# A change to a kernel

A Trainium2 kernel in raw Bass. Each change is traced through the code before it is run; then its result is given, and at the end why.

## The inputs

From the reference program:

~~~python
D_MODEL = 1024
BATCH = 1
SEQ = 512
DEPTH = 2
GRID_W = 64
HEAD_DIM = 64
QBLK = 128
EPS = 1e-6
NEG_INF = -1e30
ROPE_THETA = 10000.0
A_HEADS = 4
A_WIN_R = 8
A_WIN_C = 16
A_COL_BLK = 16
A_KEY_COLS = 32
B_HEADS = 4
B_KV_HEADS = 2
B_WINDOW = 128
T5_BUCKETS = 32
T5_MAX_DIST = 128
C_HEADS = 4
C_KV_HEADS = 2
D_HEADS = 4
D_Q_LORA = 256
D_KV_LORA = 128
D_NOPE = 64
D_ROPE = 32
D_V = 64
N_BRANCH = 4
BRANCH_W = 256
D_FF = ((8 * D_MODEL + 3 * 256 - 1) // (3 * 256)) * 256
A_W = A_HEADS * HEAD_DIM
B_QW = B_HEADS * HEAD_DIM
B_KVW = B_KV_HEADS * HEAD_DIM
C_QW = C_HEADS * HEAD_DIM
C_KVW = C_KV_HEADS * HEAD_DIM
IN_SPLITS = (A_W, A_W, A_W, B_QW, B_KVW, B_KVW, C_QW, C_KVW, C_KVW,
             D_Q_LORA, D_KV_LORA, D_ROPE, N_BRANCH * D_MODEL)
IN_WIDTH = sum(IN_SPLITS)
kernel_name = 'hybrid_gated_encoder_block'
_drawn_inputs = setup_inputs
def setup_inputs(seed: int = 0) -> dict:
    key = jax.random.key(seed)
    ks = jax.random.split(key, 20)
    f32 = jnp.float32
    def nrm(k, shape, scale):
        return jax.random.normal(k, shape, f32) * scale
    def gain(k, shape):
        return 1.0 + 0.05 * jax.random.normal(k, shape, f32)
    return {
        'x': nrm(ks[0], (BATCH, SEQ, D_MODEL), 1.0),
        'w_in': nrm(ks[1], (DEPTH, D_MODEL, IN_WIDTH), D_MODEL ** -0.5),
        'a_rpb': nrm(ks[2], (DEPTH, A_HEADS, 2 * A_WIN_R - 1, 2 * A_WIN_C - 1), 0.5),
        'b_sink': nrm(ks[3], (DEPTH, B_HEADS), 1.0),
        't5_bias': nrm(ks[4], (T5_BUCKETS, B_HEADS), 0.5),
        'c_q_norm': gain(ks[5], (DEPTH, HEAD_DIM)),
        'c_k_norm': gain(ks[6], (DEPTH, HEAD_DIM)),
        'd_q_norm': gain(ks[7], (DEPTH, D_Q_LORA)),
        'd_kv_norm': gain(ks[8], (DEPTH, D_KV_LORA)),
        'd_w_q_up': nrm(ks[9], (DEPTH, D_Q_LORA, D_HEADS * (D_NOPE + D_ROPE)), D_Q_LORA ** -0.5),
        'd_w_kv_up': nrm(ks[10], (DEPTH, D_KV_LORA, D_HEADS * (D_NOPE + D_V)), D_KV_LORA ** -0.5),
        'w_branch': nrm(ks[11], (DEPTH, N_BRANCH, BRANCH_W, D_MODEL), BRANCH_W ** -0.5),
        'w_out': nrm(ks[12], (DEPTH, D_MODEL, D_MODEL), D_MODEL ** -0.5),
        'ln_pre_mix': gain(ks[13], (DEPTH, D_MODEL)),
        'ln_post_mix': gain(ks[14], (DEPTH, D_MODEL)),
        'ln_pre_ffn': gain(ks[15], (DEPTH, D_MODEL)),
        'ln_post_ffn': gain(ks[16], (DEPTH, D_MODEL)),
        'ffn_w_gu': nrm(ks[17], (DEPTH, D_MODEL, 2 * D_FF), D_MODEL ** -0.5),
        'ffn_w_down': nrm(ks[18], (DEPTH, D_FF, D_MODEL), D_FF ** -0.5),
    }
def setup_inputs(seed=0):
    import zlib
    import numpy as np
    out = dict(_drawn_inputs(seed))
    spreads = {}
    factors = {'b_sink': 8.0, 'c_q_norm': 3.47, 'c_k_norm': 3.959, 'd_q_norm': 2.903}
    for name, (base, spread) in spreads.items():
        noise = np.random.default_rng([zlib.crc32(name.encode()), seed]).standard_normal(out[name].shape)
        drawn = base * np.exp(spread * noise) if base else spread * noise
        out[name] = __import__('jax').numpy.asarray(drawn.astype(out[name].dtype))
    for name, factor in factors.items():
        out[name] = (out[name] * factor).astype(out[name].dtype)
    return out
~~~

## The kernel

This version passes the check below. Parts that the changes do not touch are left out, as marked.

~~~python
from contextlib import ExitStack
import numpy as np
import concourse.bass as bass
from concourse import mybir
ALU = mybir.AluOpType
ACT = mybir.ActivationFunctionType
AX = mybir.AxisListType
F32 = mybir.dt.float32
F32R = mybir.dt.float32r
I32 = mybir.dt.int32
P = 128
DM = 1024
KD = DM // P
S = 512
NT = S // P
L = 2
# ... lines 17 to 26 left out
N_LAT = W_IN_AT["gates"] - W_IN_AT["Dlat"]
# ... lines 28 to 38 left out
PIECES += [(f"out{j}", 2048) for j in range(N_OUT)] + [(f"gu{j}", 2048) for j in range(N_GU)]
PIECES += [(f"down{d}{h}", 1408) for d in range(KD) for h in range(2)]
# ... lines 41 to 46 stand in the diff
    MAIN += [("gate", _b, j) for j in range(EARLY * (_b == "A"), KD)]
    MAIN += [("gate", "A", j) for j in range(EARLY * (_b == "D"))] + [("y", _b, j) for j in range(KD)]
MAIN_AT = {n: i for i, n in enumerate(MAIN)}
# ... lines 50 to 59 left out
WORK_AT = {n: i for i, n in enumerate(WORK)}
N_WORK = len(WORK)
TURN = [("stat", "pre_mix"), ("spread", "pre_mix")]
for _b in BR:
    TURN += dict(D=[("latent", c) for c in range(3)] + [(x, h) for h in range(4) for x in ("Dq", "Dk")],
                 B=["Bv0", "Bv1"], C=[("C", c) for c in range(3)]).get(_b, [])
    TURN += [("prob", _b, h, k) for h in range(4) for k in range(NT)]
for _n in ("post_mix", "pre_ffn", "post_ffn"):
# ... lines 68 to 78 stand in the diff
    SPLIT += dict(D=[("latent", c) for c in range(3)] + [("V", "D", t) for t in range(NT)]
                  + [(x, h) for h in range(4) for x in ("Dq", "Dk")],
# ... lines 81 to 89 left out
SPLIT_AT = {n: i for i, n in enumerate(SPLIT)}
N_SPLIT = len(SPLIT)
# ... lines 92 to 98 left out
def gate_points(b):
    start = BR.index(b) * BRANCH_STEPS + EARLY * STEPS * (b == "A")
    end = (BR.index(b) + 1) * BRANCH_STEPS + EARLY * STEPS * (b == "D")
    heads, last = dict(D=((4, 4, 4, 11, 4, 3, 2, 4, 0), (4, 4, 3, 8, 4, 2, 2, 3, 4)),
# ... lines 103 to 116 left out
    before, now = GATE_POINTS[b][point:point + 2]
# ... lines 118 to 140 left out
def at(l, per_layer, n):
    return l * per_layer + n
def view(ap, dims):
    return bass.AP(tensor=ap.tensor, offset=ap.offset, ap=[list(ap.ap[0])] + [list(d) for d in dims])
def program(nc, stream, x_in, const_in, params_in, rpb_in, t5_in, hot_in, out):
# ... lines 146 to 149 left out
    base = (nc.sbuf_base + 31) // 32 * 32
    def sb(name, shape, dt, offset):
        size = 4 * int(np.prod(shape[1:]))
        assert base + offset + size <= nc.sbuf_usable_end, (name, base + offset + size)
        return nc.alloc_sbuf_tensor_at(name, shape, dt, offset=base + offset)
    K = 1024
    x = sb("x", [P, KD, S], F32, 0)
    h_hi = sb("h_hi", [P, KD, S], F32R, 16 * K)
    h_lo = sb("h_lo", [P, KD, S], F32R, 32 * K)
    raw = sb("raw", [P, 2, 2048], F32, 48 * K)
    w_hi = sb("w_hi", [P, 2, 2048], F32R, 64 * K)
    w_lo = sb("w_lo", [P, 2, 2048], F32R, 80 * K)
    Z = 96 * K
# ... lines 163 to 172 left out
    qa_hi, qa_lo = (sb(f"qa_{n}", [P, 2, S], F32R, QT + o * K) for n, o in (("hi", 0), ("lo", 4)))
    ka_hi, ka_lo = (sb(f"ka_{n}", [P, 2, S], F32R, KT + o * K) for n, o in (("hi", 0), ("lo", 4)))
    qd_hi, qd_lo = (sb(f"qd_{n}", [P, 4, S], F32R, QT + o * K) for n, o in (("hi", 0), ("lo", 8)))
    kd_hi, kd_lo = (sb(f"kd_{n}", [P, 4, S], F32R, KT + o * K) for n, o in (("hi", 0), ("lo", 8)))
# ... lines 177 to 206 left out
        return dict(sq=sb(f"sq_{name}", [P, 2, S], F32, offset), sum=sb(f"sum_{name}", [P, S], F32, offset + 4 * K))
    norm_z, norm_h = scratch("z", Z + 16 * K), scratch("h", 32 * K)
    norm_f = dict(sq=sb("sq_f", [P, KD, S], F32, Z + 40 * K), sum=sb("sum_f", [P, S], F32, Z + 56 * K))
    scratch_of = dict(pre_mix=norm_f, post_mix=norm_z, pre_ffn=norm_f, post_ffn=norm_h)
    kept_h = sb("kept_h", [P, KD, S], F32, 16 * K)
    kept_m = sb("kept_m", [P, KD, S], F32, Z)
    kept_of = dict(post_mix=kept_m, post_ffn=kept_h)
    def c(name):
        return const[:, CONST[name][0]:CONST[name][1]]
    def param(name, j=0, n=1):
        a = PARAMS[name][0] + j
        return params[:, a:a + n]
    ident, mean = c("ident"), c("mean")
    negmax, sums, recip, esink, maxima = (tiny[:, 4 * i:4 * i + 4] for i in range(5))
    r_in, r_out, r_tmp = tiny[:, 0:24], tiny[:, 24:48], tiny[:, 48:72]
    r_token = tiny[:, 72:76]
# ... lines 223 to 226 left out
    with ExitStack() as ctx:
        def psum(name):
            return ctx.enter_context(nc.psum_tensor(name, [P, 512], F32))
        def sem(name):
            return ctx.enter_context(nc.semaphore(name))
        main = [psum(f"main{i}") for i in range(2)]
        work = [psum(f"work{i}") for i in range(3)]
# ... lines 234 to 239 stand in the diff
        piece_in = [sem(f"piece_in{i}") for i in range(2)]
        piece_hi = sem("piece_hi")
        piece_split = sem("piece_split")
# ... lines 243 to 245 left out
        turn_done = sem("turn_done")
        pv_done = sem("pv_done")
        hi_done = sem("hi_done")
        lo_done = sem("lo_done")
# ... lines 250 to 257 left out
        squared = sem("squared")
        kept_done = sem("kept_done")
        recip_done = sem("recip_done")
        params_in_place = sem("params_in_place")
# ... lines 262 to 265 left out
        feature_done = sem("feature_done")
        gate_scaled = sem("gate_scaled")
# ... lines 268 to 274 stand in the diff
        ffn_gate = sem("ffn_gate")
        ffn_up = sem("ffn_up")
# ... lines 277 to 294 left out
        def _(sp):
            def load(l, n, slot, size):
                sp.wait_ge(piece_split, l * NP_ + n + 1)
                src = stream[bass.ds(l * NP_ + n, 1), :, 0:size].rearrange("a p c -> (a p) c")
                sp.dma_start(raw[:, slot, 0:size], src).then_inc(piece_in[slot], 16)
            for l in range(0, L):
                for n in range(4):
                    load(l, n, n % 2, PIECES[n][1])
                    if n == 0:
                        sp.wait_ge(kept_done, at(l, 2 * KD, 2))
                        sp.dma_start(params[:, :], params_in[bass.ds(l, 1), :, :].rearrange("a p c -> (a p) c")).then_inc(params_in_place, 16)
                for i in range(2, DOWN0 // 2):
                    for s in range(2):
                        load(l, 2 * i + s, s, 2048)
# ... lines 309 to 334 stand in the diff
            def free_after(l, n):
# ... lines 336 to 347 left out
            for l in range(0, L):
# ... lines 349 to 357 stand in the diff
                for n in (DOWN0, DOWN0 + 1):
                    split(l, n, n % 2, KH * P, (main_done, at(l, N_MAIN, (n - OUT0) * 2 + WOUT0 - 2 + 1)))
# ... lines 360 to 366 stand in the diff
        def _(pe):
            pe.sem_inc(main_done, 1)
            pe.wait_ge(t5_loaded, 32)
            pe.matmul(work[0][0:4, :], t5[:, :], hot[:, :], start=True, stop=True).then_inc(t5_mm, 1)
            pe.wait_ge(t5_copied, 1)
            def three(dst, a_hi, a_lo, b_hi, b_lo, first, last, **kw):
                pe.matmul(dst, a_hi, b_hi, start=first, stop=False, **kw)
                pe.matmul(dst, a_hi, b_lo, start=False, stop=False, **kw)
                return pe.matmul(dst, a_lo, b_hi, start=False, stop=last, **kw)
            def wait_piece(l, n):
                pe.wait_ge(piece_split, at(l, NP_, n + 3))
            def wait_split(l, name):
                pe.wait_ge(lo_done, at(l, N_SPLIT, SPLIT_AT[name] + 1))
# ... lines 380 to 404 left out
            def wait_turn(l, t):
                p = t - 2
                if p < 0:
                    return
                n = TURN[p]
                if n[0] == "stat":
                    pe.wait_ge(factor_done, at(l, 4, NORMS.index(n[1]) + 1))
                elif n[1] == "pre_ffn":
                    pe.wait_ge(ffn_up, at(l, KF, KF + 2))
                elif n == ("spread", "pre_mix"):
                    pe.wait_ge(mix_factor, at(l, 1, 1))
                elif n[0] == "spread":
                    pe.wait_ge(scaled, at(l, 2 * KD, KD))
                elif n in ("Bv0", "Bv1"):
                    wait_split(l, ("V", "B", 2 * int(n[2]) + 1))
                else:
                    wait_split(l, n)
            def mean_square(l, name):
                sc, t = scratch_of[name], TURN_AT[("stat", name)]
                wait_turn(l, t)
                def tile(sq, first, last):
                    for tt in range(NT):
# ... lines 427 to 443 stand in the diff
                pe.wait_ge(factor_done, at(l, 4, NORMS.index(name) + 1))
                for tt in range(NT):
                    mm = pe.matmul(turn[t % 2][:, P * tt:P * tt + P], view(r_out[:, tt:], [[0, P]]), ident, start=True, stop=True)
                mm.then_inc(turn_done, 1)
            def gate_steps(l, b, point):
                for s in range(*GATE_POINTS[b][point:point + 2]):
# ... lines 450 to 456 left out
                    slot = PIECE[f"gate{of}{j // 2}"] % 2
                    col = 256 * k + P * (j % 2)
                    w = (w_lo if which == 2 else w_hi)[:, slot, col:col + P]
                    mm = pe.matmul(main[m % 2][:, :], w, (h_lo if which == 1 else h_hi)[:, k, :],
# ... lines 461 to 463 left out
            def by_feature(l, name, n, col, width):
                w = WORK_AT[name]
                wait_work(l, w)
                for k in range(KD):
                    a = width * k + col
                    mm = three(work[w % 3][:, :], w_hi[:, n % 2, a:a + P], w_lo[:, n % 2, a:a + P],
                               h_hi[:, k, :], h_lo[:, k, :], k == 0, k == KD - 1)
                mm.then_inc(work_done, 1)
            def by_token(l, name, n, tiles, col, cols, width):
                w = WORK_AT[name]
                wait_work(l, w)
                for i, t in enumerate(tiles):
                    dst = work[w % 3][:, i * cols:(i + 1) * cols]
                    for k in range(KD):
                        a = width * k + col
                        mm = three(dst, h_hi[:, k, P * t:P * t + P], h_lo[:, k, P * t:P * t + P],
                                   w_hi[:, n % 2, a:a + cols], w_lo[:, n % 2, a:a + cols], k == 0, k == KD - 1)
                mm.then_inc(work_done, 1)
            def turn_tiles(l, name, sources, rows=P):
                t = TURN_AT[name]
                wait_turn(l, t)
                for i, src in enumerate(sources):
                    mm = pe.transpose(turn[t % 2][0:rows, P * i:P * i + P], src, ident)
# ... lines 487 to 497 left out
            def head(l, b, h):
# ... lines 499 to 507 left out
                def turn_prob(k):
# ... lines 509 to 512 left out
                    for q in qs:
                        a = P * (k - window(b, q)[0])
                        mm = pe.transpose(turn[t % 2][:, P * q:P * q + P], prob[:, q, a:a + P], ident)
                    mm.then_inc(turn_done, 1)
                def values(k):
# ... lines 518 to 524 left out
                    mm = three(pv[:, a:z], v_hi[:, k, j, v], v_lo[:, k, j, v], pt_hi[:, k % 2, a:z],
# ... lines 526 to 543 left out
            def branch_out(l, b):
                n = PIECE[f"branch{b}"]
                wait_piece(l, n)
                for d in range(KD):
                    m = MAIN_AT[("y", b, d)]
                    wait_main(l, m)
                    for k in range(2):
# ... lines 551 to 553 left out
                        mm = three(main[m % 2][:, :], w_hi[:, n % 2, a:a + P], w_lo[:, n % 2, a:a + P],
                                   o_hi[:, k, :], o_lo[:, k, :], k == 0, k == 1)
                    mm.then_inc(main_done, 1)
            for l in range(0, L):
                for t in range(3):
                    wait_work(l, WORK_AT[f"Dlat{t}"])
                for k in range(KD):
                    if k % 4 == 0:
                        wait_piece(l, PIECE[f"Dlat{k // 4}"])
                    wait_split(l, ("h", "pre_mix", k))
                    a, slot = N_LAT * (k % 4), k // 4
                    for t in range(NT):
                        mm = three((work[t] if t < 3 else pv)[:, 0:N_LAT],
                                   h_hi[:, k, P * t:P * t + P], h_lo[:, k, P * t:P * t + P],
                                   w_hi[:, slot, a:a + N_LAT], w_lo[:, slot, a:a + N_LAT], k == 0, k == KD - 1)
                        if k == KD - 1:
# ... lines 570 to 577 stand in the diff
                for j in range(3):
                    pe.wait_ge(latents, at(l, 4, 1 if j < 2 else 2))
# ... lines 580 to 583 left out
                for t in range(NT):
                    w = WORK_AT[f"Dq{t}"]
                    wait_work(l, w)
                    for j in range(2):
                        if t == 0:
                            wait_split(l, ("latent", j))
                        mm = three(work[w % 3][:, 0:384], lat_hi[:, j, P * t:P * t + P], lat_lo[:, j, P * t:P * t + P],
                                   w_hi[:, n % 2, 384 * j:384 * j + 384], w_lo[:, n % 2, 384 * j:384 * j + 384], j == 0, j == 1)
                    mm.then_inc(work_done, 1)
# ... lines 593 to 651 left out
                for i in range(0, 2):
                    for s in range(2):
                        pe.wait_ge(piece_split, l * NP_ + 2 * i + (OUT0 + s + 3))
                        for j in range(2):
# ... lines 656 to 659 left out
                            for k in range(KD):
# ... lines 661 to 663 left out
                                mm = three(main[m % 2][:, :], w_hi[:, s, a:a + P], w_lo[:, s, a:a + P],
                                           h_hi[:, k, :], h_lo[:, k, :], k == 0, k == KD - 1)
                            mm.then_inc(main_done, 1)
                mean_square(l, "post_mix")
                spread(l, "post_mix")
                def gate_up(i, s, js, ks=range(KD), first=False):
                    for j in js if ks[0] == 0 else ():
                        pe.wait_ge(ffn_up if j else ffn_scaled, l * KF + 2 * i + s + 1)
                    for k in ks:
                        if first:
                            wait_split(l, ("h", "pre_ffn", k))
                        for j in js:
                            a = 256 * k + P * j
                            mm = three(ffn_bank[s][j][:, :], w_hi[:, s, a:a + P], w_lo[:, s, a:a + P],
                                       h_hi[:, k, :], h_lo[:, k, :], k == 0, k == KD - 1)
# ... lines 679 to 692 stand in the diff
                        gate_up(i, s, (0,))
                        gate_up(i, s, (1,))
                for i in range(0, KD // 2):
                    for d in range(2):
                        pe.wait_ge(ffn_up if d else ffn_scaled, at(l, KF, KF + 2))
                        pe.wait_ge(kept_done, l * 2 * KD + 2 * i + KD + d + 1)
                        for s in range(2):
                            pe.wait_ge(piece_split, l * NP_ + 4 * i + (DOWN0 + 2 * d + s + 3))
                            for k in range(KH):
# ... lines 702 to 704 left out
                                mm = three(main[d][:, :], w_hi[:, s, P * k:P * k + P], w_lo[:, s, P * k:P * k + P],
                                           act_hi[:, kk, :], act_lo[:, kk, :], kk == 0, kk == KF - 1)
                            mm.then_inc(main_done if s else down_half, 1)
# ... lines 708 to 710 left out
        def _(act):
            splits = iter(SPLIT[:ACT0] * L)
            def hi(l, name, dst, src, scale=1.0):
                assert next(splits) == name
                act.activation(dst, src, ACT.Copy, scale=scale).then_inc(hi_done, 1)
            def wait_turn_done(l, name):
                act.wait_ge(turn_done, at(l, N_TURN, TURN_AT[name] + 1))
            def wait_work_done(l, name):
                act.wait_ge(work_done, at(l, N_WORK, WORK_AT[name] + 1))
            copies = iter(COPY * L)
            def copy(l, name, dst, src):
                assert next(copies) == name
                act.activation(dst, src, ACT.Copy).then_inc(copied, 1)
            def keep(l, name):
                i, sc, kept = NORMS.index(name), scratch_of[name], kept_of[name]
                m0 = WOUT0 if name == "post_mix" else DOWNM0
# ... lines 727 to 751 stand in the diff
                    act.activation(gates_of[of][:, j, :], gates_of[of][:, j, :], ACT.Tanh, scale=0.5).then_inc(tanh_done, 1)
            def value_parts(l, b, t, src, scale=1.0):
                hi(l, ("V", b, t), value_place(v_hi, b, t), src, scale)
            def head(l, b, h):
                q0 = 16 * BR.index(b) + 4 * h
# ... lines 757 to 773 left out
                if h % 2:
                    act.wait_ge(pv_done, at(l, 9, 1 + 2 * BR.index(b) + h // 2 + 1))
# ... lines 776 to 780 left out
            act.sem_inc(kept_done, 2)
# ... lines 782 to 785 left out
            act.dma_start(const[:, :], const_in).then_inc(loaded, 16)
            act.wait_ge(t5_copied, 1)
            act.dma_start(t5_first, t5_row[:, :]).then_inc(t5_sem, 16)
            for l in range(0, L):
# ... lines 790 to 796 stand in the diff
                act.wait_ge(pv_done, at(l, 9, 1))
                banks = work + [pv]
                for t in range(NT):
                    r = r_token[:, t:t + 1]
                    act.activation(d_sq[:, t, 0:QL], banks[t][:, 0:QL], ACT.Square, scale=r, accum_out=r_in[:, t:t + 1])
                    e = act.activation(d_sq[:, t, QL:384], banks[t][:, QL:384], ACT.Square, scale=r, accum_out=r_in[:, NT + t:NT + t + 1])
                e.then_inc(lat_squared, 1)
                for t in range(NT):
                    assert next(copies) == f"Dlat{t}"
                    act.activation(d_tm[:, t, :], banks[t][:, 0:N_LAT], ACT.Copy, scale=r_token[:, t:t + 1]).then_inc(copied, 1)
# ... lines 807 to 874 left out
                for j in range(3):
                    wait_turn_done(l, ("C", j))
                    src = turn[TURN_AT[("C", j)] % 2][:, :]
                    if j < 2:
                        hi(l, ("C", j), qa_hi[:, j, :], src, HD ** -0.5)
                    else:
                        hi(l, ("C", j), ka_hi[:, 0, :], src)
# ... lines 882 to 885 left out
                for d in range(KD):
# ... lines 887 to 893 stand in the diff
                        act.activation(ffn_t[:, s, :], ffn_g[:, s, :], ACT.Tanh, scale=0.5).then_inc(ffn_tanh, 1)
                        act.wait_ge(ffn_full, l * KF + 2 * i + s + 1)
                        act.sem_inc(waited, 1)
                        act.activation(act_hi[:, bass.ds(2 * i + s, 1), :].rearrange("p a s -> p (a s)"), ffn_g[:, s, :],
                                       ACT.Copy).then_inc(hi_done, 1)
                keep(l, "post_ffn")
        @block.vector
# ... lines 901 to 907 stand in the diff
            def step(l, ins):
# ... lines 909 to 911 left out
            splits = iter(SPLIT[:ACT0] * L)
            def lo(l, name, dst, src, part, scale=None, after=None):
                assert next(splits) == name
                dve.wait_ge(hi_done, at(l, N_SPLIT, SPLIT_AT[after or name] + 1))
                if scale is None:
                    dve.tensor_tensor(dst, src, part.bitcast(F32), ALU.subtract).then_inc(lo_done, 1)
                else:
                    dve.scalar_tensor_tensor(out=dst, in0=src, scalar=scale, in1=part.bitcast(F32),
                                             op0=ALU.mult, op1=ALU.subtract).then_inc(lo_done, 1)
            def feature_tile(l, name, in_order=False):
# ... lines 922 to 926 left out
                dve.tensor_tensor(dst, src, factors, ALU.mult).then_inc(feature_done, 1)
            def gate_scale(l, b, point):
                for of, j in gate_tiles(b, point):
                    if j == 0 and of in BR[2:]:
                        dve.wait_ge(y_used, at(l, 4 * KD, KD * BR.index(of)))
                    m = MAIN_AT[("gate", of, j)]
                    dve.wait_ge(main_done, at(l, N_MAIN, m + 2))
                    dve.tensor_tensor(gates_of[of][:, j, :], main[m % 2][:, :], r_all[:, :], ALU.mult).then_inc(gate_scaled, 1)
# ... lines 935 to 959 stand in the diff
                step(l, dve.tensor_scalar(r_in[:, 0:NT], turn[t % 2][:, 0:NT], EPS, None, ALU.add))
                root(l, NT, factor_done)
                if keep is not None:
                    dve.wait_ge(factor_done, at(l, 4, 1))
                    dve.tensor_copy(keep, r_out[:, 0:NT]).then_inc(token_ready, 1)
# ... lines 965 to 985 stand in the diff
                last = t if b == "D" else t | 1
                lo(l, ("V", b, t), value_place(v_lo, b, t), src, value_place(v_hi, b, t), scale, after=("V", b, last))
            def norm_and_rotate(l, g0, n, gain):
# ... lines 989 to 991 left out
                step(l, dve.tensor_tensor(squares.rearrange("p (t d) -> p t d", t=NT), x, x, ALU.mult))
# ... lines 993 to 1016 left out
            def head(l, b, h):
# ... lines 1018 to 1057 left out
                if h % 2:
                    j = h // 2
                    dst, src, part = o_lo[:, j, :], pv[:, :], o_hi[:, j, :]
                    if b == "B":
                        dst, src, part = in_blocks(dst), in_sequence(src), in_blocks(part)
                    lo(l, ("o", b, j), dst, src, part)
                gate_scale(l, b, gate_point(b, h, 8))
            def gate_outputs(l, b):
                def merged_lo(d):
                    lo(l, ("merged", d), h_lo[:, d, :], merged[:, d, :], h_hi[:, d, :], 0.5)
                for d in range(KD):
                    m = MAIN_AT[("y", b, d)]
                    dve.wait_ge(main_done, at(l, N_MAIN, m + 2))
                    dve.wait_ge(tanh_done, at(l, 4 * KD, KD * BR.index(b) + d + 1))
                    dst = merged[:, d, :] if b == BR[0] else yt[:, d % 2, :]
                    if b != BR[0] and d >= 2:
                        dve.wait_ge(merged_done, at(l, 3 * KD, KD * (BR.index(b) - 1) + d - 1))
                    dve.scalar_tensor_tensor(out=dst, in0=gates_of[b][:, d, :], scalar=1.0, in1=main[m % 2][:, :],
                                             op0=ALU.add, op1=ALU.mult).then_inc(y_used, 1)
                    if b != BR[0]:
                        dve.wait_ge(y_used, at(l, 4 * KD, KD * BR.index(b) + d + 1))
                        dve.tensor_tensor(merged[:, d, :], merged[:, d, :], yt[:, d % 2, :], ALU.add).then_inc(merged_done, 1)
                    if b == BR[-1] and d >= KD - AHEAD:
                        merged_lo(d - (KD - AHEAD))
                for d in range(AHEAD, KD) if b == BR[-1] else ():
# ... lines 1083 to 1090 stand in the diff
                dve.tensor_scalar(r_in[:, 0:NT], r_in[:, 0:NT], 1.0 / QL, EPS, ALU.mult, ALU.add)
                step(l, dve.tensor_scalar(r_in[:, NT:2 * NT], r_in[:, NT:2 * NT], 1.0 / KVL, EPS, ALU.mult, ALU.add))
                root(l, 2 * NT)
                dve.tensor_copy(r_all[:, :], factor(l, "pre_mix")).then_inc(mix_factor, 1)
                dve.wait_ge(copied, at(l, N_COPY, COPY_AT["Dlat3"] + 1))
                for i, (lo_c, hi_c) in enumerate(((0, QL), (QL, QL + KVL))):
                    dve.tensor_tensor(d_tm[:, :, lo_c:hi_c], d_tm[:, :, lo_c:hi_c],
                                      view(r_out[:, NT * i:], [[1, NT], [0, hi_c - lo_c]]), ALU.mult).then_inc(latents, 1)
# ... lines 1099 to 1178 left out
                for j in range(3):
                    src = turn[TURN_AT[("C", j)] % 2][:, :]
                    if j < 2:
                        lo(l, ("C", j), qa_lo[:, j, :], src, qa_hi[:, j, :], HD ** -0.5)
                    else:
                        lo(l, ("C", j), ka_lo[:, 0, :], src, ka_hi[:, 0, :])
                for j in range(1, 4):
                    gate_scale(l, "C", j)
                for h in range(4):
# ... lines 1188 to 1200 stand in the diff
                for i in range(0, KF // 2):
                    for s in range(2):
# ... lines 1203 to 1205 left out
                        dve.wait_ge(lo_done, l * N_SPLIT + 2 * i + (ACT0 + s - 1))
                        dve.tensor_tensor(ffn_g[:, s, :], gate_bank[:, :], r_ffn[:, :], ALU.mult).then_inc(ffn_scaled, 1)
                        dve.wait_ge(ffn_tanh, n + 1)
                        dve.scalar_tensor_tensor(out=ffn_g[:, s, :], in0=ffn_t[:, s, :], scalar=1.0, in1=ffn_g[:, s, :],
                                                 op0=ALU.add, op1=ALU.mult).then_inc(ffn_gate, 1)
                        dve.wait_ge(ffn_gate, n + 1)
                        dve.wait_ge(main_done, l * N_MAIN + 4 * i + (GUM0 + 2 * s + 3))
                        dve.tensor_tensor(ffn_t[:, s, :], up_bank[:, :], r_ffn[:, :], ALU.mult).then_inc(ffn_up, 1)
                        dve.wait_ge(ffn_up, n + 3)
                        dve.scalar_tensor_tensor(out=ffn_g[:, s, :], in0=ffn_g[:, s, :], scalar=0.5, in1=ffn_t[:, s, :],
                                                 op0=ALU.mult, op1=ALU.mult).then_inc(ffn_full, 1)
                        dve.wait_ge(hi_done, l * N_SPLIT + 2 * i + (ACT0 + s + 1))
                        j = bass.ds(2 * i + s, 1)
# ... lines 1219 to 1228 stand in the diff
        k, n = w.shape
        return w.reshape(k // P, P, n).transpose(1, 0, 2).reshape(P, -1)
    def order(heads):
        return heads.reshape(4, HD, -1)[[0, 2, 1, 3]].reshape(4 * HD, -1)
    stream = np.zeros((L, NP_, P, 2048), np.float32)
    for l in range(L):
        for n, (name, size) in enumerate(PIECES):
# ... lines 1236 to 1332 left out
~~~

## The check

Each version is built for the chip and then run in the instruction-level simulator with its race detector on. The run must end, and the outputs must be finite and agree with the reference within bounds. A version can fail by a data race, a semaphore race, a deadlock, NaN or inf, wrong values, a read of memory that it has not written, or a refusal by the build. The simulator fills memory that was never written with NaN and refuses most reads of bytes that still belong to an earlier tile.

## Change 1, to the kernel above

~~~diff
--- before.py
+++ after.py
@@ -41,6 +41,7 @@
 NP_ = len(PIECES)
 PIECE = {name: n for n, (name, _) in enumerate(PIECES)}
 KH = KF // 2
+QUARTERS = 4
 EARLY = 2
 MAIN = []
 for _b in BR:
@@ -68,11 +69,9 @@
     TURN += [("stat", _n), ("spread", _n)]
 TURN_AT = {n: i for i, n in enumerate(TURN)}
 N_TURN = len(TURN)
-MIX_DVE, FFN_DVE = 3, 5
-N_X = MIX_DVE + KD
-LAG = 2
+LAST_DVE = 5
 AHEAD = 3
-X0 = KD - FFN_DVE
+N_SUM = 2 * (KD - 1)
 NORMS = ["pre_mix", "post_mix", "pre_ffn", "post_ffn"]
 SPLIT = [("h", "pre_mix", d) for d in range(KD)]
 for _b in BR:
@@ -234,6 +233,7 @@
         turn = [psum(f"turn{i}") for i in range(2)]
         pv = psum("pv")
         ffn_bank = [main, work[:2]]
+        x_bank = [work[2], pv]
         t5_loaded = sem("t5_loaded")
         loaded = sem("loaded")
         x_loaded = [sem(f"x_loaded{i}") for i in range(KD // 2)]
@@ -268,7 +268,8 @@
         summed = sem("summed")
         factor_done = sem("factor_done")
         scaled = sem("scaled")
-        x_dve = sem("x_dve")
+        x_done = sem("x_done")
+        x_kept = sem("x_kept")
         x_pool = sem("x_pool")
         ffn_tanh = sem("ffn_tanh")
         ffn_scaled = sem("ffn_scaled")
@@ -309,26 +310,31 @@
                 for i in range(DOWN0 // 2, NP_ // 2):
                     for s in range(2):
                         load(l, 2 * i + s, s, KH * P)
-            for d in [*range(FFN_DVE - 1), *range(FFN_DVE, KD), FFN_DVE - 1]:
-                if d < FFN_DVE:
-                    sp.wait_ge(x_dve, at(L, N_X, X0 + d + 1))
+            for d in [*range(LAST_DVE - 1), *range(LAST_DVE, KD), LAST_DVE - 1]:
+                if d < LAST_DVE:
+                    sp.wait_ge(x_done, at(L - 1, 2 * KD, KD + d + 1))
                 else:
-                    sp.wait_ge(x_pool, at(L, KD, d - FFN_DVE + 1))
+                    sp.wait_ge(x_pool, d - LAST_DVE + 1)
                 sp.dma_start(out[:, d, :], x[:, d, :]).then_inc(stored, 16)
             sp.wait_ge(stored, 16 * KD)
         @block.gpsimd
         def _(pool):
             pool.sem_inc(piece_split, 2)
-            pool.sem_inc(x_pool, X0)
             def split(l, n, slot, size, freed):
                 pool.wait_ge(piece_in[slot], l * (8 * NP_) + (n // 2 if isinstance(n, int) else n[1]) * 16 + 16)
                 pool.wait_ge(*freed)
                 pool.sem_inc(waited, 1)
-                pool.tensor_scalar(w_hi[:, slot, 0:size], raw[:, slot, 0:size], 1.0, 0.0, ALU.mult, ALU.add).then_inc(piece_hi, 1)
                 m = n if isinstance(n, int) else n[0]
-                pool.wait_ge(piece_hi, l * NP_ + m + 1)
-                pool.tensor_tensor(w_lo[:, slot, 0:size], raw[:, slot, 0:size], w_hi[:, slot, 0:size].bitcast(F32),
-                                   ALU.subtract).then_inc(piece_split, 1)
+                width = size // QUARTERS
+                parts = [slice(width * q, width * q + width) for q in range(QUARTERS)]
+                for q in range(QUARTERS + 1):
+                    if q < QUARTERS:
+                        pool.tensor_scalar(w_hi[:, slot, parts[q]], raw[:, slot, parts[q]], 1.0, 0.0, ALU.mult, ALU.add).then_inc(piece_hi, 1)
+                    if q:
+                        part = parts[q - 1]
+                        pool.wait_ge(piece_hi, l * (QUARTERS * NP_) + m * QUARTERS + q)
+                        e = pool.tensor_tensor(w_lo[:, slot, part], raw[:, slot, part], w_hi[:, slot, part].bitcast(F32), ALU.subtract)
+                e.then_inc(piece_split, 1)
             ends = dict(Dup=(work_done, "Dkv3"),
                         Aq=(work_done, "Aq1"), Ak=(work_done, "Ak1"), Av=(work_done, "Av1"), Bq=(work_done, "Bq1"),
                         Bkv=(work_done, "Bv"), Cq=(work_done, "Cq1"), Ckv=(work_done, "Ckv1"))
@@ -349,9 +355,6 @@
                 split(l, 0, 0, PIECES[0][1], (main_done, at(l, N_MAIN, 1)))
                 for n in range(1, GU0 + 2):
                     split(l, n, n % 2, PIECES[n][1], free_after(l, n - 2) if n >= 2 else (main_done, at(l, N_MAIN, 1)))
-                for d in range(MIX_DVE, KD):
-                    pool.wait_ge(scaled, at(l, 2 * KD, d + 1))
-                    pool.tensor_tensor(x[:, d, :], x[:, d, :], kept_m[:, d, :], ALU.add).then_inc(x_pool, 1)
                 for i in range(GU0 // 2 + 1, DOWN0 // 2):
                     for s in range(2):
                         split(l, (2 * i + s, i), s, 2048, (main_done, at(l, N_MAIN, (2 * i + s - OUT0) * 2 + WOUT0 - 2 + 1)))
@@ -360,7 +363,7 @@
                 for i in range(DOWN0 // 2 + 1, NP_ // 2):
                     split(l, (2 * i, i), 0, KH * P, (down_half, l * KD + i - DOWN0 // 2))
                     split(l, (2 * i + 1, i), 1, KH * P, (main_done, at(l, N_MAIN, DOWNM0 + i - DOWN0 // 2 + 1)))
-                for i, d in enumerate(range(FFN_DVE, KD)):
+                for i, d in enumerate(range(LAST_DVE, KD) if l == L - 1 else ()):
                     pool.wait_ge(scaled, at(l, 2 * KD, KD + i + 1))
                     pool.tensor_tensor(x[:, d, :], x[:, d, :], kept_h[:, d, :], ALU.add).then_inc(x_pool, 1)
         @block.tensor
@@ -427,17 +430,20 @@
                         mm = pe.matmul(turn[t % 2][:, tt:tt + 1], sq[:, P * tt:P * tt + P], mean,
                                        start=first and tt == 0, stop=last, skip_group_check=True)
                     return mm
-                if name == "pre_mix":
-                    pe.wait_ge(summed, at(l, 4 * KD - 2, KD))
-                    tile(sc["sum"][:, :], True, True).then_inc(turn_done, 1)
-                elif name == "pre_ffn":
-                    pe.wait_ge(summed, at(l, 4 * KD - 2, 3 * KD - 1))
-                    tile(sc["sum"][:, :], True, True).then_inc(turn_done, 1)
-                else:
-                    pe.wait_ge(summed, at(l, 4 * KD - 2, 2 * KD - 1 if name == "post_mix" else 4 * KD - 2))
-                    tile(sc["sum"][:, :], True, False)
-                    pe.wait_ge(squared, at(l, 4 * KD, KD * (NORMS.index(name) + 1)))
-                    tile(sc["sq"][:, 1, :], False, True).then_inc(turn_done, 1)
+                pe.wait_ge(summed, at(l, N_SUM, KD - 1 if name == "post_mix" else 2 * KD - 2))
+                tile(sc["sum"][:, :], True, False)
+                pe.wait_ge(squared, at(l, 4 * KD, KD * (NORMS.index(name) + 1)))
+                tile(sc["sq"][:, 1, :], False, True).then_inc(turn_done, 1)
+            def square_step(l, name, k):
+                t = TURN_AT[("stat", name)]
+                if k == 0:
+                    wait_turn(l, t)
+                pe.wait_ge(squared, at(l, 4 * KD, KD * NORMS.index(name) + k + 1))
+                for tt in range(NT):
+                    mm = pe.matmul(turn[t % 2][:, tt:tt + 1], norm_f["sq"][:, k, P * tt:P * tt + P], mean,
+                                   start=k == 0 and tt == 0, stop=k == KD - 1, skip_group_check=True)
+                if k == KD - 1:
+                    mm.then_inc(turn_done, 1)
             def spread(l, name):
                 t = TURN_AT[("spread", name)]
                 wait_turn(l, t)
@@ -570,8 +576,12 @@
                             mm.then_inc(work_done if t < 3 else pv_done, 1)
                     if k == 3:
                         mm.then_inc(lat_half, 1)
-                pe.wait_ge(loaded, 16)
-                mean_square(l, "pre_mix")
+                    if l:
+                        square_step(l, "pre_mix", k)
+                if l == 0:
+                    pe.wait_ge(loaded, 16)
+                    for k in range(KD):
+                        square_step(l, "pre_mix", k)
                 gate_steps(l, "D", 0)
                 spread(l, "pre_mix")
                 gate_steps(l, "D", 1)
@@ -679,14 +689,14 @@
                             if k == KD - 1:
                                 mm.then_inc(main_done, 1)
                 wait_piece(l, GU0)
-                gate_up(0, 0, (0, 1), first=True)
+                for k in range(KD):
+                    gate_up(0, 0, (0, 1), range(k, k + 1), first=True)
+                    square_step(l, "pre_ffn", k)
                 wait_piece(l, GU0 + 1)
-                gate_up(0, 1, (0,), range(2))
-                mean_square(l, "pre_ffn")
-                gate_up(0, 1, (0,), range(2, KD))
-                gate_up(0, 1, (1,), range(1))
+                gate_up(0, 1, (0,), range(4))
                 spread(l, "pre_ffn")
-                gate_up(0, 1, (1,), range(1, KD))
+                gate_up(0, 1, (0,), range(4, KD))
+                gate_up(0, 1, (1,))
                 for i in range(1, KF // 2):
                     for s in range(2):
                         pe.wait_ge(piece_split, l * NP_ + 2 * i + (GU0 + s + 3))
@@ -727,25 +737,22 @@
                 for d in range(KD):
                     act.wait_ge(main_done, at(l, N_MAIN, m0 + d + 2))
                     if d >= 2:
-                        act.wait_ge(summed, at(l, 4 * KD - 2, (KD if name == "post_mix" else 3 * KD - 1) + d - 1))
+                        act.wait_ge(summed, at(l, N_SUM, (0 if name == "post_mix" else KD - 1) + d - 1))
                     act.activation(sc["sq"][:, d % 2, :], main[d % 2][:, :], ACT.Square).then_inc(squared, 1)
                     act.activation(kept[:, d, :], main[d % 2][:, :], ACT.Copy, scale=param(name, d)).then_inc(kept_done, 1)
-            def mixer_input(l):
+            def norm_input(l, name, d, src):
+                hi(l, ("h", name, d), h_hi[:, d, :], src, param(name, d))
+                act.activation(norm_f["sq"][:, d, :], src, ACT.Square).then_inc(squared, 1)
+            def first_input():
                 for d in range(KD):
                     act.wait_ge(x_loaded[d // 2], 16)
-                    act.wait_ge(x_dve, at(l, N_X, X0 + d + 1 if d < FFN_DVE else N_X))
-                    if d >= FFN_DVE:
-                        act.wait_ge(x_pool, at(l, KD, d - FFN_DVE + 1))
-                    hi(l, ("h", "pre_mix", d), h_hi[:, d, :], x[:, d, :], param("pre_mix", d))
-                    act.activation(norm_f["sq"][:, d, :], x[:, d, :], ACT.Square).then_inc(squared, 1)
-            def ffn_input(l):
+                    norm_input(0, "pre_mix", d, x[:, d, :])
+            def next_input(l, name, done, banks):
                 for d in range(KD):
-                    if d < MIX_DVE:
-                        act.wait_ge(x_dve, at(l, N_X, N_X + d + 1))
-                    else:
-                        act.wait_ge(x_pool, at(l, KD, X0 + d - MIX_DVE + 1))
-                    hi(l, ("h", "pre_ffn", d), h_hi[:, d, :], x[:, d, :], param("pre_ffn", d))
-                    act.activation(norm_f["sq"][:, d, :], x[:, d, :], ACT.Square).then_inc(squared, 1)
+                    act.wait_ge(x_done, done + d + 1)
+                    hi(l, ("h", name, d), h_hi[:, d, :], banks[d % 2][:, :], param(name, d))
+                    act.activation(x[:, d, :], banks[d % 2][:, :], ACT.Copy).then_inc(x_kept, 1)
+                    act.activation(norm_f["sq"][:, d, :], banks[d % 2][:, :], ACT.Square).then_inc(squared, 1)
             def gate_tanh(l, b, point):
                 for of, j in gate_tiles(b, point):
                     act.wait_ge(gate_scaled, at(l, 4 * KD, KD * BR.index(of) + j + 1))
@@ -790,7 +797,10 @@
                 line = rpb_in[bass.ds(l, 1), :]
                 act.dma_start(rpb_line, bass.AP(tensor=line.tensor, offset=line.offset, ap=[[0, 16], [1, N_RPB]])).then_inc(rpb_sem, 16)
                 act.wait_ge(params_in_place, 16 * l + 16)
-                mixer_input(l)
+                if l == 0:
+                    first_input()
+                else:
+                    next_input(l, "pre_mix", at(l - 1, 2 * KD, KD), main)
                 act.wait_ge(t5_sem, 16 * l + 16)
                 act.dma_start(t5_line, bass.AP(tensor=t5_first.tensor, offset=0, ap=[[0, P], [1, 4 * BIAS_X]])).then_inc(t5_sem, 16)
                 act.wait_ge(token_ready, at(l, 1, 1))
@@ -887,7 +897,7 @@
                     act.wait_ge(merged_done, at(l, 3 * KD, 2 * KD + d + 1))
                     hi(l, ("merged", d), h_hi[:, d, :], merged[:, d, :], 0.5)
                 keep(l, "post_mix")
-                ffn_input(l)
+                next_input(l, "pre_ffn", at(l, 2 * KD, 0), x_bank)
                 for i in range(0, KF // 2):
                     for s in range(2):
                         act.wait_ge(ffn_scaled, l * KF + 2 * i + s + 3)
@@ -901,7 +911,6 @@
         def _(dve):
             dve.sem_inc(ffn_scaled, 2)
             dve.sem_inc(ffn_up, 2)
-            dve.sem_inc(x_dve, X0 + KD)
             dve.wait_ge(t5_mm, 1)
             dve.tensor_copy(t5_row[:, :], work[0][0:4, :]).then_inc(t5_copied, 1)
             steps = [0]
@@ -935,25 +944,24 @@
             def root(l, n, last=None):
                 v, y, t = r_in[:, 0:n], r_out[:, 0:n], r_tmp[:, 0:n]
                 step(l, dve.tensor_scalar(y.bitcast(I32), v.bitcast(I32), -0.5, float(0x5F3759DF), ALU.mult, ALU.add))
-                for i in range(3):
+                for i in range(2):
                     step(l, dve.tensor_tensor(t, y, y, ALU.mult))
                     step(l, dve.scalar_tensor_tensor(out=t, in0=t, scalar=-0.5, in1=v, op0=ALU.mult, op1=ALU.mult))
                     e = dve.scalar_tensor_tensor(out=y, in0=t, scalar=1.5, in1=y, op0=ALU.add, op1=ALU.mult)
-                    if i == 2 and last is not None:
+                    if i == 1 and last is not None:
                         e.then_inc(last, 1)
                     else:
                         step(l, e)
-            def sum_squares(l, name, tiles):
-                base = dict(pre_mix=0, post_mix=KD, pre_ffn=2 * KD - 1, post_ffn=3 * KD - 1)[name]
+            def sum_squares(l, name):
+                base = dict(post_mix=0, post_ffn=KD - 1)[name]
                 i, sc = NORMS.index(name), scratch_of[name]
-                ring = sc["sq"].shape[1]
-                for d in range(tiles):
+                for d in range(KD - 1):
                     dve.wait_ge(squared, at(l, 4 * KD, KD * i + d + 1))
                     if d == 0:
                         dve.tensor_copy(sc["sum"][:, :], sc["sq"][:, 0, :]).then_inc(summed, 1)
                     else:
-                        dve.wait_ge(summed, at(l, 4 * KD - 2, base + d))
-                        dve.tensor_tensor(sc["sum"][:, :], sc["sum"][:, :], sc["sq"][:, d % ring, :], ALU.add).then_inc(summed, 1)
+                        dve.wait_ge(summed, at(l, N_SUM, base + d))
+                        dve.tensor_tensor(sc["sum"][:, :], sc["sum"][:, :], sc["sq"][:, d % 2, :], ALU.add).then_inc(summed, 1)
             def token_factor(l, name, keep=None):
                 t = TURN_AT[("stat", name)]
                 dve.wait_ge(turn_done, at(l, N_TURN, t + 1))
@@ -965,21 +973,38 @@
             def factor(l, name):
                 dve.wait_ge(turn_done, at(l, N_TURN, TURN_AT[("spread", name)] + 1))
                 return turn[TURN_AT[("spread", name)] % 2][:, :]
-            def mixer_input(l):
+            def first_input():
                 for d in range(KD):
-                    lo(l, ("h", "pre_mix", d), h_lo[:, d, :], x[:, d, :], h_hi[:, d, :], param("pre_mix", d))
-                sum_squares(l, "pre_mix", KD)
-                token_factor(l, "pre_mix", r_token)
+                    lo(0, ("h", "pre_mix", d), h_lo[:, d, :], x[:, d, :], h_hi[:, d, :], param("pre_mix", d))
+                token_factor(0, "pre_mix", r_token)
             def output_factor(l, name):
-                sum_squares(l, name, KD - 1)
+                sum_squares(l, name)
                 dve.wait_ge(kept_done, at(l, 2 * KD, KD * (name == "post_ffn") + KD + 2))
                 token_factor(l, name)
-            def add_output(l, name, d, i, add):
-                n, kept = KD * (name == "post_ffn") + i + 1, kept_of[name]
-                dve.tensor_tensor(kept[:, d, :], kept[:, d, :], factor(l, name), ALU.mult).then_inc(scaled, 1)
-                if add:
-                    dve.wait_ge(scaled, at(l, 2 * KD, n))
-                    dve.tensor_tensor(x[:, d, :], x[:, d, :], kept[:, d, :], ALU.add).then_inc(x_dve, 1)
+            def residual(l, name, then, banks):
+                first, kept = at(l, 2 * KD, KD * (name == "post_ffn")), kept_of[name]
+                to = "pre_ffn" if then == l else "pre_mix"
+                def low(d):
+                    lo(then, ("h", to, d), h_lo[:, d, :], banks[d % 2][:, :], h_hi[:, d, :], param(to, d))
+                for d in range(KD):
+                    if d >= 2:
+                        dve.wait_ge(x_kept, first + d - 1)
+                        dve.wait_ge(squared, at(then, 4 * KD, KD * NORMS.index(to) + d - 1))
+                    dve.tensor_tensor(banks[d % 2][:, :], kept[:, d, :], factor(l, name), ALU.mult).then_inc(scaled, 1)
+                    dve.wait_ge(scaled, first + d + 1)
+                    dve.tensor_tensor(banks[d % 2][:, :], x[:, d, :], banks[d % 2][:, :], ALU.add).then_inc(x_done, 1)
+                    if d == 0:
+                        dve.wait_ge(params_in_place, 16 * then + 16)
+                    else:
+                        low(d - 1)
+                low(KD - 1)
+            def last_output(l):
+                first = at(l, 2 * KD, KD)
+                for i, d in enumerate([*range(LAST_DVE, KD), *range(LAST_DVE)]):
+                    dve.tensor_tensor(kept_h[:, d, :], kept_h[:, d, :], factor(l, "post_ffn"), ALU.mult).then_inc(scaled, 1)
+                    if d < LAST_DVE:
+                        dve.wait_ge(scaled, first + i + 1)
+                        dve.tensor_tensor(x[:, d, :], x[:, d, :], kept_h[:, d, :], ALU.add).then_inc(x_done, 1)
             def wait_work_done(l, name):
                 dve.wait_ge(work_done, at(l, N_WORK, WORK_AT[name] + 1))
             def value_parts(l, b, t, src, scale=None):
@@ -1083,8 +1108,12 @@
                     merged_lo(d)
             for l in range(0, L):
                 steps[0] = 0
-                dve.wait_ge(params_in_place, 16 * l + 16)
-                mixer_input(l)
+                if l == 0:
+                    dve.wait_ge(params_in_place, 16)
+                    first_input()
+                else:
+                    residual(l - 1, "post_ffn", l, main)
+                    token_factor(l, "pre_mix", r_token)
                 dve.wait_ge(loaded, 16)
                 dve.wait_ge(lat_squared, at(l, 1, 1))
                 dve.wait_ge(turn_done, at(l, N_TURN, TURN_AT[("spread", "pre_mix")] + 1))
@@ -1188,13 +1217,7 @@
                     head(l, "C", h)
                 gate_outputs(l, "C")
                 output_factor(l, "post_mix")
-                for d in range(KD + LAG):
-                    if d < KD:
-                        add_output(l, "post_mix", d, d, d < MIX_DVE)
-                    if d >= LAG:
-                        e = d - LAG
-                        lo(l, ("h", "pre_ffn", e), h_lo[:, e, :], x[:, e, :], h_hi[:, e, :], param("pre_ffn", e))
-                sum_squares(l, "pre_ffn", KD)
+                residual(l, "post_mix", l, x_bank)
                 token_factor(l, "pre_ffn")
                 step(l, dve.tensor_copy(r_ffn[:, :], factor(l, "pre_ffn")))
                 dve.sem_inc(waited, 1)
@@ -1219,10 +1242,8 @@
                         dve.tensor_tensor(act_lo[:, j, :].rearrange("p a s -> p (a s)"), ffn_g[:, s, :],
                                           act_hi[:, j, :].rearrange("p a s -> p (a s)").bitcast(F32), ALU.subtract).then_inc(lo_done, 1)
                 output_factor(l, "post_ffn")
-                for i, d in enumerate([*range(FFN_DVE, KD), *range(FFN_DVE)]):
-                    add_output(l, "post_ffn", d, i, d < FFN_DVE)
-                dve.wait_ge(x_dve, at(l, N_X, N_X + MIX_DVE + FFN_DVE))
-                dve.sem_inc(x_dve, X0)
+                if l == L - 1:
+                    last_output(l)
                 dve.sem_inc(chain, N_CHAIN - steps[0])
 def weight_stream(w_in, w_q, w_kv, w_branch, w_out, w_gu, w_down):
     def piece(w):
~~~

### Trace

1. The hunks in order.
- `QUARTERS = 4` is added.
- `MIX_DVE`, `FFN_DVE`, `N_X`, `LAG` and `X0` go. `LAST_DVE = 5` and `N_SUM = 14` come in.
- `x_bank = [work[2], pv]` names two PSUM banks.
- Semaphore `x_dve` becomes `x_done`, and `x_kept` is added.
- The store waits use `x_done` and `x_pool`. The Pool `split` runs in quarters on `piece_hi`.
- The Pool post_mix adds are removed. The Pool post_ffn adds run in the last layer only.
- `mean_square` is cut down. `square_step` reads `norm_f["sq"]` into `turn`.
- `square_step` for pre_mix and pre_ffn is placed on PE, and the `gate_up` order changes.
- ACT `keep` counts change. ACT `first_input` reads `x` and writes `h_hi` and `sq`; `next_input` reads banks and writes `h_hi`, `x` and `sq`.
- DVE `root` does two rounds, `sum_squares` is shortened, and `residual` and `last_output` are new.

2. Pool quarters. The sizes 2048 and 1408 give widths 512 and 352. The Dlat pieces hold 4·`N_LAT`, which divides by 4; the other sizes are left out. For piece m, trip q waits for `piece_hi` ≥ 4(l·NP_+m)+q, and q+1 hi parts have been issued at most. The increments are in-order on one engine, and `piece_split` rides on the last subtract. This closes.

3. Counts of `summed`. Each layer gives 7+7 = 14. PE waits for 7 and 14. ACT at post_mix d=2 waits for 1, and at post_ffn d=7 for 7+6 = 13. All are reachable. `squared` stays at 32 per layer.

4. Counts of `x_done`, `scaled` and `x_kept`. Layer 0 post_mix has `first` = 0 and gives 1..8. `residual(0,"post_ffn",1,main)` has `first` = 8 and gives 9..16. Layer 1 post_mix has `first` = 16 and gives 17..24. `last_output` brings `x_done` to 25..29. The store waits for 16+8+d+1 = 25..29. Pool waits for `scaled` 25..27, which are d = 5, 6, 7 in that order. ACT `done` is 0, 8 and 16, and `x_kept` follows the same numbering. The counts agree.

5. Operands in `residual`. `dve.tensor_tensor(banks[d % 2], kept[:, d, :], factor(l, name))` has one PSUM input. The add has `x` in SBUF and one bank, and `low` has one bank and `h_hi`. The Trainium skill, "PSUM — Partial Sum Buffer", allows VectorE one PSUM tensor input and 4-byte writes. These are legal.

6. Bank sharing between ACT and DVE in `residual`. Can the two engines be in one bank at once? The trips for layer 0 post_mix run as follows.
- ACT `next_input` at d=0 waits for `x_done` ≥ 1. It then issues `hi(...)`, the copy `act.activation(x[:, d, :], banks[d % 2][:, :], ACT.Copy).then_inc(x_kept, 1)` and the Square with `.then_inc(squared, 1)`. All three read `work[2]`.
- DVE at d=1 writes `pv` twice and then calls `low(0)`. Inside `lo` the only wait is `dve.wait_ge(hi_done, at(l, N_SPLIT, SPLIT_AT[after or name] + 1))`, and then it reads `work[2]`.
- `hi_done` fires at the end of the first of the three ACT reads. The copy and the Square come after it.
- The waits on `x_kept` and `squared` stand under `if d >= 2`, at the head of the following trip. At d=2 they ask for `x_kept` ≥ 1, which is after `low(0)` has been issued.
- At d=4, `x_kept` ≥ 3 covers tiles 0..2, and `low(3)` then reads `pv` beside the ACT copy and Square of tile 3.
- The final `low(7)` has no such wait either.

So a VectorE read and two ScalarE reads of the same whole bank have no order between them. The same skill page states that any two engines on one bank and quadrant raise `PSUM_COLLISION`, reads against reads included, and that colliding readers get wrong data. This is a bank conflict on every tile of all three `residual` calls, and no printed line closes it.

7. Write after read on the banks. At d=2 DVE rewrites bank 0 after `x_kept` ≥ first+1 and `squared` ≥ base+1, so the ACT reads are finished. `low(0)` is a DVE read of that bank issued just before. At post_ffn the first write to `main[0]` follows `kept_done` ≥ 18 in `output_factor`. That part is ordered. The ACT write of `x[:, d]` follows `x_done`, which the DVE read of `x[:, d]` raises.

8. Aliases at post_ffn. `kept_h` shares 16K with `h_hi`. ACT writes `h_hi[:, d]` after `x_done` for tile d, and that comes after DVE has read `kept[:, d]`. `h_lo` shares 32K with `norm_h`. `low(0)` follows `factor(l,"post_ffn")`, which waits for the spread turn after the stat matmuls. `params` is reloaded after `kept_done` ≥ 18, and `low(0)` follows the wait on `params_in_place` ≥ 32. No fault shows here.

9. Later PE use of the residual banks. In layer 1 the Dlat matmuls use `work` and `pv`, while the residual uses `main`. The next PE write to `main` is in `gate_steps(l,"D",0)`, after `wait_split(("h","pre_mix",7))` and `square_step` k=7, which waits for `squared` on the last tile. Both readers are done by then. For `x_bank`, the next PE write comes after `wait_split(("h","pre_ffn",7))` and the last `square_step`. The first DVE writes to `work[2]` and `pv` follow the post_mix spread turn, which PE issues after its earlier matmuls. The ACT reads of `pv` precede `hi` calls that DVE has waited for.

10. Turn banks. `TURN` ends with stat and spread pairs, and `t % 2` uses the index within the layer. If `N_TURN` is even, stats sit in bank 0 and spreads in bank 1. The count is 2+11+2+3+64+6 = 88, so that holds. `square_step` pre_ffn at k=0 calls `wait_turn` with p = stat post_mix, so it waits on `factor_done`. Its bank differs from the spread bank that `residual` reads. In layer 1 pre_mix, t = 0 returns at once, but `wait_split` for tile 0 follows `low(0)`, which is after `token_factor` post_ffn. `spread` pre_ffn waits for `scaled` ≥ l·16+8. For spread pre_mix, `factor_done` follows the whole `residual`.

11. Accumulation in `square_step`. Only k=0, tt=0 has `start`, which clears the bits of the bank. Columns 1..3 are overwritten at k=0 and accumulated afterwards. The interleaved matmuls go to other banks, so the sums are right.

12. Deadlock. PE `square_step` k waits on ACT, ACT waits on `x_done`, and DVE waits only on ACT and earlier turns. `main` is not needed by PE meanwhile. No cycle forms.

13. `root` with two Newton rounds. From a start error near 3.4e-2, one round leaves about 1.8e-3 and two leave about 5e-6. The bounds of the check are not printed; the error is small.

14. Weighing. The unordered ScalarE and VectorE reads of one bank in step 6 are missing an order on every schedule, and they are first met in layer 0 post_mix at `low(0)` on `work[2]`. The numeric loss of step 13 is only possible and would be met later. The doubt is whether the race detector counts two reads of one bank; the check lists PSUM bank conflicts as races. The forecast is a data race.

Verdict before the run: it fails with a data race (chance of passing: 30 in 100).

### Result

The version failed with a data race.

~~~text
PsumBankConflict: PSUM bank conflict (core 0): DVE READ(work2) and the earlier Activation READ(work2) both use PSUM bank 4, partitions 0-31, and nothing orders them: the earlier instruction is Activation instruction #311 and engine DVE is only synchronized with Activation instructions through #309.
Prior Instruction I-12729 : ACT Activation out=[dt.float32@sq_f_102_set:[[4096, 128], [1, 512]]] in=[dt.float32@work2_set:[[512, 128], [1, 512]], 0, 1, 0] func=ActivationFunctionType.Square  update:S[squared]++1
Current Instruction I-14866 : DVE TensorScalarPtr wait:S[hi_done]>=126 out=[dt.float32r@h_lo_51_set:[[4096, 128], [1, 512]]] in=[dt.float32@work2_set:[[512, 128], [1, 512]], dt.float32@params_95_set+16:[[167, 128], [1, 1]], dt.float32@h_hi_50_set:[[4096, 128], [1, 512]]] op0=AluOpType.mult reverse0=False op1=AluOpType.subtract reverse1=False apply_transpose=False is_tensor_scalar_addr=False is_scalar_tensor_tensor=True is_tensor_tensor_scan=False negate_second_output=False  update:S[lo_done]++1
~~~

## Trying a fix

Step 6 found it. DVE `low(0)` reads `work2`; its wait `hi_done` >= 126 orders it only through Activation #309. Square #311, which raises `squared`, reads the same bank unordered. `low` must wait for its tile's Square, the last ACT reader; one line there serves every tile of all three `residual` calls.

~~~diff
--- before.py
+++ after.py
@@ -986,4 +986,5 @@
                 to = "pre_ffn" if then == l else "pre_mix"
                 def low(d):
+                    dve.wait_ge(squared, at(then, 4 * KD, KD * NORMS.index(to) + d + 1))
                     lo(then, ("h", to, d), h_lo[:, d, :], banks[d % 2][:, :], h_hi[:, d, :], param(to, d))
                 for d in range(KD):
~~~

`squared` counts 17 to 24 in layer 0 pre_ffn, 33 to 40 in layer 1 pre_mix and 49 to 56 in its pre_ffn now precede each `low`. ACT needs only `x_done` and `params_in_place` for that tile, both free of this wait, so no cycle forms. A later Square's increment follows the counted ones, so no semaphore race. What remains is a fault hidden behind this one, or the accuracy of two Newton rounds in `root`. Chance of passing: 77 in 100.

The patched version failed with a data race.

~~~text
RaceCondition: Single-core race (core 0)
WRITE(work2) without proper synchronization with prior op READ(work2) which is DVE instruction #625, but this WRITE is only synchronized with DVE instructions through #623.
Prior Instruction I-14867 : DVE TensorScalarPtr wait:S[hi_done]>=126 out=[dt.float32r@h_lo_51_set:[[4096, 128], [1, 512]]] in=[dt.float32@work2_set:[[512, 128], [1, 512]], dt.float32@params_95_set+16:[[167, 128], [1, 1]], dt.float32@h_hi_50_set:[[4096, 128], [1, 512]]] op0=AluOpType.mult reverse0=False op1=AluOpType.subtract reverse1=False apply_transpose=False is_tensor_scalar_addr=False is_scalar_tensor_tensor=True is_tensor_tensor_scan=False negate_second_output=False  update:S[lo_done]++1
[cut]
~~~

### A second try, on top of the first

The first cause held: the bank conflict is gone, and another fault that it hid now shows. The prior operation, DVE #625, is `low(0)`, reading `work2`; the current instruction is cut, but by the code the next write there is the multiply of trip d = 2. The DVE order is multiply 0, add 0, multiply 1, add 1, `low(0)`, multiply 2, so #623 is multiply 1, covered by the wait on `scaled`. The trip-2 waits on `x_kept` and `squared` bring in only ACT, itself released by add 0; nothing waits for `low(0)`. The change put `low` on the two-bank ring without that wait. Trip d needs `lo_done` for tile d - 2 before its write. One line in the `if d >= 2` block of `residual` mends all three calls.

~~~diff
--- before.py
+++ after.py
@@ -991,4 +991,5 @@
                     if d >= 2:
                         dve.wait_ge(x_kept, first + d - 1)
+                        dve.wait_ge(lo_done, at(then, N_SPLIT, SPLIT_AT[("h", to, d - 2)] + 1))
                         dve.wait_ge(squared, at(then, 4 * KD, KD * NORMS.index(to) + d - 1))
                     dve.tensor_tensor(banks[d % 2][:, :], kept[:, d, :], factor(l, name), ALU.mult).then_inc(scaled, 1)
~~~

`low(d - 2)` is issued in trip d - 1, so its `lo_done` increment always arrives, and the count is the one `wait_split` uses. Later increments are issued by DVE after the wait, so they are safe. The last two tiles of each call are followed by PE writes behind `wait_split`, or, in the last call, by no further write to their banks. The open risks are `chain` against the left-out `N_CHAIN`, and the accuracy of two rounds in `root`. Chance of passing: 77 in 100.

The patched version passed the check.

The pass confirms the `lo_done` wait: the race is gone and no further fault shows, though nothing was run on a chip. The patch cures both faults. With `low` waiting on `squared`, the older `x_kept` and `squared` waits under `if d >= 2` add no order, since `low(d - 2)` has already waited for that Square. What is given up is the overlap of `low(d)` with the Copy and Square of the same tile; the residual stays in the banks. The worries about `chain` and `root` rested partly on left-out lines and did not come true.

## Why change 1 failed

The first rule comes from the message and the Trainium skill, "PSUM — Partial Sum Buffer": two engines on one bank and quadrant collide, reads against reads included, and colliding readers mostly get wrong data. A chip would be harmed whenever the reads overlap (not run). Before the change, `lo` and the ACT reads took `x` from SBUF, so no bank was shared.

The second rule comes from the second message: the race detector does not take issue order on DVE as completion. A DVE write over bytes that an earlier DVE instruction reads needs an explicit drain between the two, or must be ordered, by a wait or a chain of waits, after an increment that the reading instruction, or a DVE compute instruction issued between it and the write, raises. Before the change, no DVE write followed the `lo` of a tile onto the buffer that it read within the loop: each tile had its own slice of `x`. The two-bank ring made tile d overwrite what `low(d - 2)` reads.

The trace in hindsight. The forecast was right, by the real cause. Step 6 decided it: it named `low(0)`, `work[2]`, the lone `hi_done` wait and the unordered Copy and Square. The result settles the doubt of step 14: the detector counts two reads of one bank. One clause of step 14 is false: it says that the check lists PSUM bank conflicts as races, but the printed check names no bank conflict, and it is the result that classes the bank conflict as a data race.

Step 7 is wrong where it calls DVE's rewrite after `low(0)` ordered. It rested on issue order alone, and the first try's run reported that very read against a later write; the `lo_done` wait closed it. Step 12 is wrong where it says that DVE waits only on ACT and earlier turns: at `d == 0` it also waits on `params_in_place`, which SP's DMA raises; the patched version ran without a deadlock. Step 13's doubt closes too: the patched version keeps two rounds in `root` and passes. Step 2 rested on piece sizes that are left out, step 9 on left-out lines of `gate_steps`.

To carry over. When a change moves an operand from SBUF into a PSUM bank that ScalarE and VectorE both read, check that the second engine waits on the first engine's last read of that bank, not its first; two reads collide too. When the banks form a ring, check also that each rewrite is ordered after the last read by every engine, its own included.
